# A change to a kernel

A Trainium2 kernel in raw Bass. Each change is traced through the code before it is run; then its result is given, and at the end why.

## The inputs

From the reference program:

~~~python
D_MODEL = 1024
BATCH = 1
SEQ = 128
DEPTH = 2
DEC_BATCH = 1
DEC_SEQ = 512
PAST_LEN = 128
GRID_W = 64
Q_BLOCK = 128
ROPE_BASE = 10000.0
NORM_EPS = 1e-6
HA = 4
DA = 64
HB = 4
NOPE = 64
ROPE_B = 32
VB = 128
Q_LORA = 192
KV_LORA = 128
HC = 8
NC = 64
W_LORA = 64
A_LORA = 64
G_LORA = 128
WKV_LN_EPS = 64e-5
WKV_DECAY_SCALE = 0.606531
HD = 8
PD = 64
G_SSM = 2
NS = 64
CHUNK = 128
D_INNER = HD * PD
CONV_CH = D_INNER + 2 * G_SSM * NS
F_FF = 2816
A_COLS = 3 * HA * 2 * DA
B_COLS = Q_LORA + KV_LORA + ROPE_B
C_COLS = 3 * HC * NC + 2 * W_LORA + 2 * A_LORA + G_LORA
D_COLS = D_INNER + CONV_CH + HD
MIX_WIDTH = HA * 2 * DA + HB * VB
kernel_name = 'hybrid_diffusion_trunk_step'
~~~

The reference program's inputs, by name, type and shape:

~~~text
x_prompt: float32 [1, 128, 1024]
x_sample: float32 [1, 512, 1024]
cache_l0_k: float32 [1, 4, 128, 128]
cache_l0_v: float32 [1, 4, 128, 128]
cache_l0_ckv: float32 [1, 128, 128]
cache_l0_kpe: float32 [1, 128, 32]
state_l1_wkv_fwd: float32 [1, 8, 64, 64]
state_l1_wkv_bwd: float32 [1, 8, 64, 64]
state_l1_ssm_fwd: float32 [1, 8, 64, 64]
state_l1_ssm_bwd: float32 [1, 8, 64, 64]
c: float32 [1, 1024]
c_ctx: float32 [1024]
ada_w_0: float32 [1024, 6144]
ada_b_0: float32 [6144]
norm1_0: float32 [1024]
norm2_0: float32 [1024]
ffn_up_0: float32 [1024, 5632]
ffn_conv_w_0: float32 [3, 5632]
ffn_conv_b_0: float32 [5632]
ffn_down_0: float32 [2816, 1024]
l0_w_in: float32 [1024, 1888]
l0_lambda_q1: float32 [64]
l0_lambda_k1: float32 [64]
l0_lambda_q2: float32 [64]
l0_lambda_k2: float32 [64]
l0_subln: float32 [128]
l0_q_norm: float32 [192]
l0_w_uq: float32 [192, 384]
l0_kv_norm: float32 [128]
l0_w_ukv: float32 [128, 768]
l0_w_out: float32 [1024, 1024]
ada_w_1: float32 [1024, 6144]
ada_b_1: float32 [6144]
norm1_1: float32 [1024]
norm2_1: float32 [1024]
ffn_up_1: float32 [1024, 5632]
ffn_conv_w_1: float32 [3, 5632]
ffn_conv_b_1: float32 [5632]
ffn_down_1: float32 [2816, 1024]
l1_w_in: float32 [1024, 3208]
l1_mu: float32 [1920]
l1_w0: float32 [2, 512]
l1_w2: float32 [2, 64, 512]
l1_a0: float32 [2, 512]
l1_a2: float32 [2, 64, 512]
l1_g2: float32 [128, 512]
l1_k_k: float32 [512]
l1_k_a: float32 [512]
l1_r_k: float32 [8, 64]
l1_ln_w: float32 [512]
l1_ln_b: float32 [512]
l1_conv_w: float32 [3, 768]
l1_conv_b: float32 [768]
l1_A_log: float32 [2, 8]
l1_dt_bias: float32 [2, 8]
l1_D: float32 [2, 8]
l1_gnorm: float32 [512]
l1_w_out: float32 [1024, 1024]
norm_f: float32 [1024]
~~~

## The kernel

This version passes the check below. Parts that the changes do not touch are left out, as marked.

~~~python
import math
from contextlib import ExitStack
import numpy as np
import concourse.bass as bass
from concourse import mybir
F32 = mybir.dt.float32
F32R = mybir.dt.float32r
ALU = mybir.AluOpType
ACT = mybir.ActivationFunctionType
AXX = mybir.AxisListType.X
P = 128
D = 1024
KT = D // P
NL, NP_, NPAST = 512, 128, 128
NT = NL + NP_
NK = NT + NPAST
FF = 2816
FT = FF // P
# ... lines 19 to 21 left out
QK = NOPE + ROPE
HC, NC_ = 8, 64
HD, PD, NS = 8, 64, 64
NCH = NT // P
DEC = 0.606531
EPS = 1e-6
ADA_FIRST = 4
RING = 2
BATCH = (24 - ADA_FIRST) // 2
COND0 = 2 * (BATCH - 1)
SLOT = 4096
SEG = ((0, NL), (NL, NT))
HALF = ((0, NT // 2), (NT // 2, NT))
DT_ROWS = ((0, 0), (8, 0), (16, 0), (32, 1), (40, 1), (48, 1), (64, 0), (96, 1))
def param_columns():
    at, n = {}, 0
# ... lines 38 to 44 left out
        at[name] = n
        n += w
    return at, n
def const_columns():
    at, n = {}, 0
# ... lines 50 to 52 left out
        at[name] = (n, w)
        n += w
    return at, n
def build(nc, t_in, t_out):
# ... lines 57 to 59 left out
    with ctx:
# ... lines 61 to 65 left out
        def bank(b, n=512, p0=0, p1=P):
            return ps_all[p0:p1, 512 * b:512 * b + n]
# ... lines 68 to 84 left out
        small = sb("small", 160)
        cond_b = sb("cond", COND0 + 32 * KT)
        WN = 30528
        work = placed("work", WN)
# ... lines 89 to 104 left out
        def pc(name, i=0, w=1, p0=0, p1=P):
            return par[p0:p1, PC[name] + i:PC[name] + i + w]
# ... lines 107 to 111 left out
        def plan():
            def ada(l, b):
                blocks.append(("ada", kblock(t_in[f"ada_w_{l}"], 512 * b, 512 * b + 512)))
            for l in range(2):
# ... lines 116 to 129 left out
                for b in range(FT // 2):
                    src = up.rearrange("(k p) c -> p k c", p=P)
# ... lines 132 to 138 left out
        for n, (_, parts) in enumerate(blocks):
# ... lines 140 to 143 left out
        def next_block(pe):
            n = used[0]
            used[0] += 1
            _, parts = blocks[n]
# ... lines 148 to 150 left out
        S = {}
        def sg(name):
            if name not in S:
                S[name] = sem(name)
            return S[name]
# ... lines 156 to 162 left out
        class Chain:
            def __init__(self, eng, name):
                self.eng, self.sem, self.n = eng, sg(name), 0
            def __call__(self, ins):
                self.n += 1
                ins.then_inc(self.sem, 1)
                self.eng.wait_ge(self.sem, self.n)
        def mm(pe, out, lhsT, rhs, first=True, last=True):
            return pe.matmul(out, lhsT, rhs, start=first, stop=last)
        def project(pe, pair, lhs, rhs, nk, p1=P, toks=SEG, p0=0, before=None):
# ... lines 173 to 186 left out
        def project_split(pe, pair, wh, wl, xh, xl, nk, before=None, p1=P, toks=HALF, cut=NT // 2):
# ... lines 188 to 266 left out
        def spread(dve, i, half, heads):
# ... lines 268 to 281 left out
        def norm_act(act, shift):
# ... lines 283 to 287 left out
            for t in range(KT):
                act.wait_ge(sg("norm_scaled"), t + 1)
                act.activation(hn(t, 0, NL), hn(t, 0, NL), ACT.Identity, bias=shift(t, 0)).then_inc(sg("hn_ready"), 1)
                act.activation(hn(t, NL, NT), hn(t, NL, NT), ACT.Identity, bias=shift(t, 1)).then_inc(sg("hn_ready"), 1)
# ... lines 292 to 299 left out
        def norm_dve(dve, gain, ch, meanwhile):
            dve.wait_ge(sg("norm_root"), 1)
            ch(dve.reciprocal(root(0, 1), root(0, 1)))
            spread(dve, 0, 2, 1).then_inc(sg("norm_rep"), 1)
# ... lines 304 to 363 left out
        def part_root(act, s, p):
            a, b = PARTS[p]
            act.wait_ge(sg("norm_sum"), part_sem(s, p))
            act.activation(small[:, 110 + a // P:110 + b // P], bank(6 + p, (b - a) // P), ACT.Sqrt, bias=small[:, 16:17],
                           scale=1.0 / D).then_inc(sg("norm_root"), 1)
# ... lines 369 to 373 left out
        def part_spread(dve, s, p, ch):
# ... lines 375 to 378 left out
            dve.tensor_copy(stat[:, NT + a:NT + b].rearrange("p (c x) -> p c x", x=P),
                            r.unsqueeze(2).to_broadcast([P, (b - a) // P, P])).then_inc(sg("norm_rep"), 1)
# ... lines 381 to 420 left out
        def out_w_lo(dve, b, part):
# ... lines 422 to 425 left out
            at = SLOT * (n % RING) + w * part
# ... lines 427 to 532 left out
        tk = area(W0)
# ... lines 534 to 536 left out
        def conv3_dve(dve, acc, psrc, w0, w2, ch, final=None):
# ... lines 538 to 573 left out
        def w_lo_dve(dve, l, f, part, parts):
# ... lines 575 to 578 left out
            at = SLOT * (n % RING) + w * part
# ... lines 580 to 592 left out
        def ffn_pe(pe, l):
            s = 2 * l
            for b in range(FT // 2):
                wh, wl = split_block(pe, l, b)
                def column(n, toks=HALF, before=None):
                    c = 256 * (n % 2) + P * (n // 2 % 2)
                    return project_split(pe, n % 3, lambda k: wh[:, k, c:c + P], lambda k: wl[:, k, c:c + P], xh, xl, KT,
                                         before, toks=toks, cut=up_cut(n))
# ... lines 601 to 604 left out
                if b == 0:
# ... lines 606 to 609 left out
                    column(0, LATE, lambda k: x_ready(pe, s, 1, k)).then_inc(sg("up_prod"), 1)
                    column(1, LATE).then_inc(sg("up_prod"), 1)
                    column(2, LATE).then_inc(sg("up_prod"), 1)
                for n in range(4 * b, 4 * b + 4):
                    if n >= 3:
                        pe.wait_ge(sg("conv_done"), 2 * FT * l + n - 2)
                        column(n).then_inc(sg("up_prod"), 1)
# ... lines 617 to 646 left out
        def ffn_act(act, l, shift):
            for m in range(FT):
                for half in range(2):
# ... lines 650 to 653 left out
                    act.activation(tile(cacc, 2 * (m % 2) + half), spair(n % 3, cut=up_cut(n)), ACT.Identity,
                                   bias=pc(f"ffn_b{l}", half * FT + m), scale=cw(l, 1, half * FT + m))\
# ... lines 656 to 731 left out
        tk = area(W0)
# ... lines 733 to 742 left out
        def rope(dve, x, x_raw, psum, cos, sin, ch, p0=0, p1=P, done=None):
# ... lines 744 to 758 left out
        def m0_w_hi(act, j, part):
# ... lines 760 to 766 left out
            at = SLOT * (i % RING) + w * part
            act.activation(m0_hi[j][:, w * part:w * part + w], ring[:, at:at + w], ACT.Copy).then_inc(sg("in_hi"), 1)
        def m0_w_lo(dve, j, part):
            w = m0_w(j) // 4
            dve.wait_ge(sg("in_hi"), 4 * (j - 1) + part + 1)
            at = SLOT * (m0_block[j] % RING) + w * part
# ... lines 773 to 796 left out
        def mix0_pe(pe):
# ... lines 798 to 825 left out
            for tt in range(5):
# ... lines 827 to 842 left out
                elif tt == 2:
# ... lines 844 to 846 left out
                    mm(pe, bank(5, 2), ones[0:64, :], small[0:64, 26:28]).then_inc(sg("lam_sum"), 1)
# ... lines 848 to 859 left out
        def mix0_act(act):
# ... lines 861 to 864 left out
            for m in range(8):
                act.wait_ge(sg("m0_prod"), n + 1)
                psum = lambda a, b: pair_ap(n % 3, a, b) if m < 4 else spair(n % 3, a, b)
                if m < 4:
                    act.activation(q(m), psum(0, NT), ACT.Copy, scale=DA ** -0.5).then_inc(sg("m0_copied"), 1)
# ... lines 870 to 895 left out
            def squares(k):
# ... lines 897 to 903 left out
            def low_root(k):
                _, mat, scale, eps, _ = low_norms[2][k]
                act.wait_ge(sg("st_sum"), 2 + k)
                act.activation(root(k, 1), bank(6, NCH), ACT.Sqrt, bias=small[:, eps:eps + 1], scale=scale).then_inc(sg("st_root"), 1)
            squares(0)
            for tt in range(5):
# ... lines 910 to 918 left out
                elif tt == 3:
                    act.wait_ge(sg("lam_sum"), 1)
                    act.activation(small[:, 28:30], bank(5, 2), ACT.Exp).then_inc(sg("lam_exp"), 1)
        def mix0_dve(dve, ch):
            lp = par[0:64, PC["lam"]:PC["lam"] + 4].rearrange("p (a b) -> p a b", b=2)
            dve.tensor_tensor(small[0:64, 26:28], lp[:, :, 0], lp[:, :, 1], ALU.mult).then_inc(sg("lam_prod"), 1)
# ... lines 925 to 932 left out
            def roped(m):
                dve.wait_ge(sg("m0_rot"), m + 1)
                if m < 8:
                    src = q(m, 0, NL) if m < 4 else kk_(m - 4, 0, NL)
# ... lines 937 to 941 left out
            def low_spread(k):
                dve.wait_ge(sg("st_root"), k + 1)
                ch(dve.reciprocal(root(k, 1), root(k, 1)))
                spread(dve, k, k % 2, 1).then_inc(sg("st_rep"), 1)
# ... lines 946 to 980 left out
        def att_pe(pe, g):
# ... lines 982 to 1037 left out
            def products(u):
                if 0 <= u < len(units):
                    if g == 1 and u == 0:
                        pe.wait_ge(sg("head_root"), 1)
# ... lines 1042 to 1062 left out
        def att_act(act, g):
# ... lines 1064 to 1066 left out
            def exps(u, s):
# ... lines 1068 to 1076 left out
                act.activation(pb, pair_ap(i % 2, 0, w), ACT.Exp, bias=small[:, c:c + 1],
                               accum_out=small[:, c + 4:c + 5]).then_inc(sg(x + "exp"), 1)
# ... lines 1079 to 1132 left out
        def att_dve(dve, g, ch):
# ... lines 1134 to 1143 left out
            def weigh(u, s):
# ... lines 1145 to 1152 left out
                if s == 0:
                    ins = dve.tensor_scalar(pb, pb, small[:, c + 4:c + 5], None, ALU.mult)
                    ins.then_inc(sg(x + ("half" if g == 0 else "probs")), 1)
                else:
                    pb2 = pr_b[:, (u % 2) * 2 * NT + NT:(u % 2) * 2 * NT + NT + w]
                    ch(dve.tensor_tensor(small[:, c + 4:c + 5], small[:, c + 4:c + 5], small[:, NEGLAM:NEGLAM + 1], ALU.mult))
                    dve.wait_ge(sg(x + "half"), u + 1)
# ... lines 1160 to 1220 left out
        def up0_query_act(act, hd):
            act.wait_ge(sg("u0_prod"), hd + 1)
            act.activation(q_b[0:QK, NT * hd:NT * hd + NT], pair_ap(hd % 2, 0, NT, 0, QK), ACT.Copy,
                           scale=QK ** -0.5).then_inc(sg("u0_copied"), 1)
# ... lines 1225 to 1264 left out
        def up0_act(act):
# ... lines 1266 to 1270 left out
            act.activation(sub_rows, pair_ap(3), ACT.Sqrt, bias=small[:, 16:17], scale=1.0 / P).then_inc(sg("head_root"), 1)
# ... lines 1272 to 1284 left out
        def up0_dve(dve, ch):
# ... lines 1286 to 1293 left out
            dve.wait_ge(sg("head_root"), 1)
            dve.reciprocal(sub_rows, sub_rows).then_inc(sg("sub_spread"), 1)
        CB = WN - 15 * NT - 3 * 512
        tk = area(CB)
        rkv_b, low_b = tk(12 * NT), tk(3 * NT)
        w2s, a2s, g2s = tk(512), tk(512), tk(512)
        r_ = lambda j, a=0, b=NT: tile(rkv_b, j, a, b)
        k_ = lambda j, a=0, b=NT: tile(rkv_b, 4 + j, a, b)
        v_ = lambda j, a=0, b=NT: tile(rkv_b, 8 + j, a, b)
        low = lambda i, a=0, b=NT: tile(low_b, i, a, b)
        tk = area(W0)
# ... lines 1305 to 1310 stand in the diff
        in_block = [n for n, b in enumerate(blocks) if b[0] == "win"][-len(IN_COLS):]
        in_start = {sum(IN_COLS[:q]): q for q in range(len(IN_COLS))}
        in_w = lambda q: KT * (IN_CUTS[q][1] - IN_CUTS[q][0])
        def in_rounded(q):
            if q == 0:
                at = SLOT * (in_block[0] % RING) + SLOT // 2
                return wl_b[:, at:at + in_w(0)]
# ... lines 1318 to 1324 left out
        def in_lo(dve, q):
            i, w = in_block[q], in_w(q)
            dve.wait_ge(sg("in_hi"), 12 + q + 1)
            at = SLOT * (i % RING)
# ... lines 1329 to 1334 left out
        def mix1_pe(pe):
            n = 0
            for q, cols in enumerate(IN_COLS):
# ... lines 1338 to 1342 left out
                def column(m, p1=P, toks=HALF, before=None):
                    c = P * m
                    return project_split(pe, n % 3, lambda k: wh[:, k, c:c + p1], lambda k: wl[:, k, c:c + p1], xh, xl, KT,
                                         before, p1, toks, in_cut(n))
# ... lines 1347 to 1350 left out
                if q == 0:
                    column(0, toks=EARLY, before=first)
                    part_turn(pe, 1, 1)
                    n = 1
                    column(1, toks=EARLY)
                    n = 0
                for m in range(cols):
                    if n >= 3:
                        pe.wait_ge(sg("p1_done"), n - 2)
# ... lines 1360 to 1366 stand in the diff
                        pe.wait_ge(sg("dt_raw"), 1)
                        for a, b in HALF:
                            ins = mm(pe, spair(10 % 3, a, b, 0, 104), dt_sel, dt_raw[:, a:b])
                        ins.then_inc(sg("dt_rows"), 1)
                    for j in KK_AT.get(n - 2, ()):
                        pe.wait_ge(sg("head_sq"), 4 + j + 1)
                        for k in range(NCH):
                            ins = pe.matmul(bank(6)[:, 10 * j + 2 * k:10 * j + 2 * k + 2], tile(sqb, j % 2)[:, P * k:P * k + P], blk2,
# ... lines 1375 to 1380 stand in the diff
            if n < 8:
                return xs_b, n - 4, n - 4
# ... lines 1383 to 1386 left out
            return low_b, n - 23, n - 11
        def p1_taps(n):
            _, _, i = p1_dst(n)
            if n < 10:
                return pc("conv_w", i), pc("conv_w", 6 + i), pc("conv_w", 12 + i), pc("conv_b", i)
            return (small[:, MUH + i:MUH + i + 1], small[:, MU1 + i:MU1 + i + 1], small[:, MUH + i:MUH + i + 1], 0.0)
        CONV_N = [n for n in range(4, 26) if n != 10]
        def softplus_act(act):
            act.wait_ge(sg("sp_abs"), 1)
            act.activation(spa[0:104, :], spa[0:104, :], ACT.Exp, scale=-1.0).then_inc(sg("dt_steps"), 1)
            act.wait_ge(sg("dt_steps"), 2)
            act.activation(spa[0:104, :], spa[0:104, :], ACT.Ln, bias=1.0).then_inc(sg("dt_steps"), 1)
        SILU_N = (4, 5, 6, 7, 8, 9, 0, 1, 2, 3)
        def mix1_act(act):
            act.activation(small[0:56, EXPA:EXPA + 1], pc("A_log", 0, 1, 0, 56), ACT.Exp).then_inc(sg("dt_steps"), 1)
            act.wait_ge(sg("mu_ready"), 1)
            for n in range(26):
# ... lines 1404 to 1410 left out
                buf, t, _ = p1_dst(n)
                _, w1, _, b = p1_taps(n)
                act.activation(tile(buf, t), spair(n % 3), ACT.Identity, bias=b, scale=w1).then_inc(sg("p1_centre"), 1)
# ... lines 1414 to 1418 left out
                if 13 <= n < 13 + len(SILU_N):
                    act.wait_ge(sg("p1_done"), 10)
                    buf, t, _ = p1_dst(SILU_N[n - 13])
                    act.activation(tile(buf, t), tile(buf, t), ACT.Silu).then_inc(sg("p1_silu"), 1)
                for j in KK_AT.get(n, ()):
                    act.wait_ge(sg("dq_ready"), 1)
                    act.wait_ge(sg("p1_done"), 16 + j)
# ... lines 1426 to 1431 stand in the diff
                        .then_inc(sg("head_root"), 1)
        spa, dA, cumA = sqb[:, 0:NT], sqb[:, NT:2 * NT], stat[:, 0:NT]
        def softplus_start_dve(dve):
            dve.scalar_tensor_tensor(spa[0:104, :], dq_b[0:104, :], -1.0, dq_b[0:104, :], ALU.mult, ALU.max).then_inc(sg("sp_abs"), 1)
        def decay_dve(dve, ch):
# ... lines 1437 to 1442 left out
            ch(dve.tensor_scalar(dA[0:56, :], dq_b[0:56, :], small[0:56, EXPA:EXPA + 1], -1.0, ALU.mult, ALU.mult))
# ... lines 1444 to 1447 left out
            ch(dve.tensor_tensor(c3(dq_b, 32, 56), c3(dq_b, 32, 56), c3(cumA, 32, 56)[:, :, P - 1:P].to_broadcast([24, 5, P]),
# ... lines 1449 to 1454 left out
            for p0, p1, c0, sign in ((0, 8, 0, -1.0), (32, 40, 32, -1.0), (64, 72, 0, 1.0), (96, 104, 32, 1.0)):
                ins = dve.tensor_scalar(dt_turn[p0:p1, c0:c0 + 8], ident[p0:p1, p0:p1], sign, None, ALU.mult)
            ins.then_inc(sg("dq_ready"), 1)
        def mix1_dve(dve, ch):
            ch(dve.tensor_scalar(small[:, MUH:MUH + 15], pc("mu", 0, 15), 0.5, None, ALU.mult))
            ch(dve.tensor_scalar(small[:, KA1:KA1 + 4], pc("k_a", 0, 4), -1.0, 1.0, ALU.mult, ALU.add))
            ch(dve.tensor_tensor(small[:, DSUM:DSUM + 4], pc("Dskip", 0, 4), pc("Dskip", 4, 4), ALU.add))
            dve.tensor_scalar(small[:, MU1:MU1 + 15], pc("mu", 0, 15), -1.0, 1.0, ALU.mult, ALU.add).then_inc(sg("mu_ready"), 1)
            ch(dve.memset(dq_b[:, :], 0.0))
# ... lines 1464 to 1469 stand in the diff
                    in_lo(dve, in_start[n] + 1)
                if n < 4:
                    dve.wait_ge(sg("p1_prod"), n + 1)
                    dve.tensor_copy(tile(zg_b, n), spair(n % 3, cut=in_cut(n))).then_inc(sg("p1_done"), 1)
                elif n == 10:
# ... lines 1475 to 1477 left out
                    ins = dve.tensor_scalar(dq_b[0:104, :], spair(n % 3, 0, NT, 0, 104), pc("dt_bias", 0, 1, 0, 104), None, ALU.add)
                    ins.then_inc(sg("p1_done"), 1)
                    dve.wait_ge(sg("p1_done"), n + 1)
                    softplus_start_dve(dve)
                else:
                    c += 1
                    dve.wait_ge(sg("p1_centre"), c)
                    buf, t, _ = p1_dst(n)
                    w0, _, w2, _ = p1_taps(n)
                    conv3_dve(dve, lambda a, b: tile(buf, t, a, b), lambda a, b: spair(n % 3, a, b), w0, w2, ch,
                              sg("p1_done"))
                    if n == 14:
                        decay_dve(dve, ch)
                    if n == 16:
                        ssd_tables_dve(dve, ch)
# ... lines 1493 to 1498 stand in the diff
        tk = area(SSD0 + 2 * 512)
        btok, tokD, de_b = tk(5 * P), tk(5 * 40), tk(16)
# ... lines 1501 to 1503 left out
        tk = area(SSD0 + 2 * IN_W)
        c_reset, c_sel, c_rmask, _, c_gm = tk(NT), tk(6 * P), tk(8), tk(512), tk(2 * P)
        sst = tk(2 * 256)
        SSD_C = SSD0 + 2 * IN_W
        assert SSD_C + NT + 6 * P + 8 + 512 + 2 * P + 512 <= CB
        tk = area(0)
        M_b, _, er_b, ct_b = tk(2 * 1024), tk(2 * 512), tk(2 * 512), tk(2 * 512)
# ... lines 1511 to 1519 left out
        def ssd_expand(dve, i):
            c = EXP_ORDER[i]
            dve.tensor_tensor(exp_r[c][:, :].rearrange("p (r t) -> p r t", t=P),
                              dq_b[:, P * c:P * c + P].unsqueeze(1).to_broadcast([P, 4, P]),
                              c_rmask[:, 0:4].unsqueeze(2).to_broadcast([P, 4, P]), ALU.mult).then_inc(sg("ssd_rows"), 1)
# ... lines 1525 to 1542 left out
        def ssd_prep_act(act):
            for c, (tokens, mixed, _) in enumerate(PREP_BANKS):
# ... lines 1545 to 1549 left out
                if c == 0:
                    act.activation(de_b[:, 0:1], ones[:, 0:1], ACT.Exp)
        def ssd_prep_pe(pe):
# ... lines 1553 to 1563 stand in the diff
                        pe.wait_ge(sg("p1_done"), 26)
                for t in range(4):
                    pe.transpose(bank(tokens)[:, P * t:P * t + P], tile(xs_b, t, P * c, P * c + P), ident[:, :])
# ... lines 1567 to 1630 left out
        def ssd_act(act):
            for u in range(10):
# ... lines 1633 to 1640 left out
                act.activation(er(u), bank(4), ACT.Exp).then_inc(sg("ssd_er"), 1)
# ... lines 1642 to 1645 left out
                for hd in range(8):
                    ins = act.activation(M3[:, hd, :], ps_all[:, 1024 * x + P * hd:1024 * x + P * hd + P], ACT.Exp,
                                         bias=tokD[:, 40 * c + 32 * d + hd:40 * c + 32 * d + hd + 1])
# ... lines 1649 to 1656 stand in the diff
            pool.wait_ge(sg("ssd_tokcp"), 5)
            for u in range(10):
# ... lines 1659 to 1662 left out
                pool.tensor_tensor(by_r(ct_b[:, 512 * x:512 * x + 512]), by_r(er(u)), bc_b[:, NT + P * c:NT + P * c + P].unsqueeze(1).to_broadcast([P, 4, P]),
# ... lines 1664 to 1668 left out
                pool.tensor_tensor(by_head(xde_b, 512 * x), by_head(xtok, 512 * c),
                                   de_b[:, 8 * x:8 * x + 8].unsqueeze(2).to_broadcast([P, 8, 64]), ALU.mult).then_inc(sg("ssd_xde"), 1)
                pool.wait_ge(sg("ssd_xde"), u + 1)
# ... lines 1672 to 1678 stand in the diff
                dve.wait_ge(sg("ssd_de"), u + 1)
                M = M_b[:, 1024 * (u % 2):1024 * (u % 2) + 1024].rearrange("p (g r t) -> p g r t", g=2, r=4)
                dve.tensor_tensor(M, M, gram_b[:, c, :, :].unsqueeze(2).to_broadcast([P, 2, 4, P]), ALU.mult).then_inc(sg("ssd_m"), 1)
# ... lines 1682 to 1705 left out
            for u in range(11):
                if u < 10:
# ... lines 1708 to 1713 stand in the diff
        tk = area(0)
        AR_b, BK_b = tk(2 * (64 + 2 * NT)), tk(3 * NT)
        UV_b, sf_b = tk(4 * NT), tk(512)
# ... lines 1717 to 1723 stand in the diff
        assert 2688 + 3 * NT + 8 * NT + 9 * NT + 3 * 650 + 572 + 2 * P + 13 * 64 <= CB
        assert 2688 + 3 * NT + 8 * NT + 8 * NT + 3 * 650 + 572 + 2 * P + 13 * 64 <= SSD_C + NT + 6 * P + 8 + 512 + 2 * P
# ... lines 1726 to 1728 left out
        en_b, agx_b, km_b = stat[:, 0:650], sqb[:, 0:NT], sqb[:, NT:2 * NT]
        c10 = lambda ap: ap.rearrange("p (c t) -> p c t", c=NC)
# ... lines 1731 to 1735 left out
        one = lambda buf, n: c10(buf[:, NT * (n % 2):NT * (n % 2) + NT])
        X_, XT_ = lambda n: one(X_b, n), lambda n: one(XT_b, n)
        V_, W_, RP_, PH_, ZP_ = c10(V_b), c10(W_b), c10(RP_b), c10(PH_b), c10(ZP_b)
        en65, ep65, sw65 = c10(en_b), c10(cum_b), c10(swx_b)
# ... lines 1740 to 1747 left out
        BESIDE = (
            (("lora", 1, 0), ("uw", -1, 0), ("uw", -1, 1)), (("lora", 1, 1),), (), (("uw", -1, 2), ("scan", 1, 0)),
            (("phi", -1, 0), ("phi", -1, 1), ("z", -1, 0)), (("phi", -1, 2), ("prod", 1, 0), ("z", -1, 1)),
            (("chain", -1, 0), ("prod", 1, 1), ("yi", -1, 0), ("prod", 1, 2), ("yi", -1, 1), ("chain", -1, 1)), (("vt", 1, 0),),
            (("prod", 1, 3), ("prod", 1, 4)), (("chain", -1, 2), ("vt", 1, 1)), (("atok", 1, 0),),
            (("vt", 1, 2), ("gram", 1, 0), ("chain", -1, 3)), (("gram", 1, 1),), (("chain", -1, 4),),
            (("gram", 1, 2), ("chain", -1, 5)), (("atok", 1, 1), ("lkv", 1, 0), ("chain", -1, 6)),
            (("bktok", 1, 0), ("lkv", 1, 1)), (("chain", -1, 7), ("bktok", 1, 1)), (("x0", 1, 0), ("chain", -1, 8)),
            (("x0", 1, 1), ("ye", -1, 0), ("ye", -1, 1)))
        TURNED = (0, "scan", 1, 2, 3)
        ONCE = {1: (("sums", 0, 0),), 4: (("spread", 1, 0),), 6: (("turn", 1, 0),), 7: (("turn", 1, 1), ("spread", 2, 0)),
# ... lines 1759 to 1767 stand in the diff
                [("yi", n, 0), ("yi", n, 1)] + [("chain", n, i) for i in range(9)] + [("ye", n, 0), ("ye", n, 1)]
        def wkv_order():
            yield from wkv_first()
            for n in range(JOBS):
                for slot, beside in enumerate(BESIDE):
# ... lines 1773 to 1776 left out
                    for kind, to, i in beside:
                        if 0 <= n + to < JOBS:
                            if kind != "vt" or (n + to) % 2 == 0:
# ... lines 1780 to 1794 left out
        def claim(pe, kind, n, i, x=0):
            u = piece_use[kind, n, i][x]
            if u >= 3:
                pe.wait_ge(read_sem(4 + u % 3), u // 3)
# ... lines 1799 to 1805 stand in the diff
            for kind, n, i in wkv_order():
                j, d = n // 2, n % 2
                if kind == "sums":
                    to = claim(pe, kind, n, i)
                    pe.wait_ge(sg("head_sq"), 4 + 4 + 1)
                    for t in range(4):
                        for c in range(NCH):
# ... lines 1813 to 1815 left out
                elif kind == "turn":
                    pe.wait_ge(sg("wkv_spread"), n + 1)
# ... lines 1818 to 1822 left out
                elif kind == "lora":
# ... lines 1824 to 1826 left out
                    ins.then_inc(sg("wkv_lora"), 1)
# ... lines 1828 to 1846 left out
                elif kind == "vt":
                    to = claim(pe, kind, n, i)
                    for w in range(4 * i, min(4 * i + 4, 11)):
                        at = (8 + j) * NT + 64 * (w - 1)
                        ins = pe.transpose(bank(to)[:, P * (w - 4 * i):P * (w - 4 * i) + P], work[:, CB + at:CB + at + P], ident[:, :])
                    ins.then_inc(sg("wkv_vt"), 1)
                elif kind == "atok":
# ... lines 1854 to 1857 left out
                    for c in range(c0, c1):
                        for e in range(2):
                            p0, p1 = ROWS[e]
                            at = 1344 * (n % 2) + 64 + P * c - 64 * e
# ... lines 1862 to 1864 left out
                elif kind == "lkv":
                    if i == 0:
                        pe.wait_ge(*evacuated("gram", n, 2, 1))
                        if d == 0:
                            pe.wait_ge(*evacuated("vt", n, 2))
# ... lines 1870 to 1917 left out
                elif kind == "uw":
# ... lines 1919 to 1921 left out
                    for half in range(2):
                        pe.wait_ge(*evacuated("atok", n, half, 1))
# ... lines 1924 to 1929 left out
                elif kind == "phi":
                    pe.wait_ge(*evacuated("uw", n, i))
                    for half in range(2):
                        pe.wait_ge(*evacuated("bktok", n, half, 1))
# ... lines 1934 to 1949 left out
                elif kind == "chain":
                    c, _ = chain_steps(d)[0][i]
# ... lines 1952 to 1978 left out
        def wkv_act(act):
            act.wait_ge(sg("wkv_half"), 1)
            for kind, n, i in wkv_order():
                j, d = n // 2, n % 2
                half = lambda x=0: bank(bank_of(kind, n, i, x), 320).rearrange("p (c t) -> p c t", c=5)
# ... lines 1984 to 1991 left out
                elif kind == "lora":
                    act.wait_ge(sg("wkv_lora"), 2 * n + i + 1)
                    done(act.activation(sw65[:, 5 * i:5 * i + 5, 1:65], half(), ACT.Tanh,
                                        bias=hb_b[:, 4 * d + j:4 * d + j + 1], scale=0.5))
                    done(act.activation(c10(agx_b)[:, 5 * i:5 * i + 5, :], half(1), ACT.Tanh,
                                        bias=hb_b[:, 8 + 4 * d + j:9 + 4 * d + j], scale=0.5), 1)
                elif kind == "scan":
                    act.wait_ge(sg("wkv_scan"), n + 1)
                    act.activation(en_b[:, :], cum_b[:, :], ACT.Exp, scale=-0.5 * DEC)
                    act.activation(cum_b[:, :], cum_b[:, :], ACT.Exp, scale=0.5 * DEC).then_inc(sg("wkv_exp"), 1)
# ... lines 2002 to 2009 left out
                elif kind == "vt":
                    act.wait_ge(sg("wkv_vt"), 3 * j + i + 1)
                    w0, w1 = 4 * i, min(4 * i + 4, 11)
# ... lines 2013 to 2022 left out
                elif kind == "lkv":
                    act.wait_ge(sg("wkv_lkv"), 2 * n + i + 1)
                    c0, c1 = HALF5[i]
                    done(act.activation(RH(n)[:, c0:c1, 0, :], half(), ACT.Copy))
                elif kind == "x0":
                    act.wait_ge(sg("wkv_x0"), 2 * n + i + 1)
                    c0, c1 = HALF5[i]
                    done(act.activation(X_(n)[:, c0:c1, :], half(), ACT.Copy))
                elif kind == "uw":
# ... lines 2032 to 2035 left out
                    for e in range(2):
                        p0, p1 = ROWS[e]
# ... lines 2038 to 2054 stand in the diff
                j, d = n // 2, n % 2
                kk3, r3, ag3, km3 = c10(merged(j)), c10(r_(j)), c10(agx_b), c10(km_b)
                psum = lambda w, k, x=0: bank(bank_of(kind, n, i, x), w * k).rearrange("p (c t) -> p c t", t=w)
                done = lambda ins, x=0: ins.then_inc(read_sem(bank_of(kind, n, i, x)), 1)
                if kind == "spread":
                    if TURNED[n] == "scan":
                        dve.wait_ge(*evacuated("sums", 0, 0))
                        ch(dve.reciprocal(root(0, 1), root(0, 1)))
                        dve.tensor_copy(spread_of(n).rearrange("p (c x) -> p c x", c=NCH),
                                        root(0, 1).unsqueeze(2).to_broadcast([P, NCH, P])).then_inc(sg("wkv_spread"), 1)
                    else:
                        at = KK_ROOT + 10 * TURNED[n]
                        r = small[:, at:at + 10].rearrange("p (c e) -> p c e", c=NCH)
                        dve.tensor_copy(spread_of(n).rearrange("p (c e x) -> p c e x", c=NCH, e=2),
                                        r.unsqueeze(3).to_broadcast([P, NCH, 2, 64])).then_inc(sg("wkv_spread"), 1)
                elif kind == "turn":
# ... lines 2071 to 2077 left out
                    else:
                        t = TURNED[n]
                        ins = dve.scalar_tensor_tensor(merged(t, P * c0, P * c1), k_(t, P * c0, P * c1), pc("k_k", t), factor,
                                                       ALU.mult, ALU.mult)
                    done(ins)
                elif kind == "scan":
                    dve.wait_ge(sg("wkv_sw"), 2 * n + 2)
                    dve.tensor_tensor_scan(cum_b[:, :], c_reset2[:, :], swx_b[:, :], 0.0, ALU.mult, ALU.add)\
                        .then_inc(sg("wkv_scan"), 1)
                elif kind == "prod":
                    up, dn = (slice(1, 65), slice(0, 64))
                    fall_r, fall_a, rise = (en65[:, :, up], en65[:, :, dn], ep65[:, :, up]) if d == 0 else \
                        (ep65[:, :, dn], ep65[:, :, up], en65[:, :, dn])
                    if i == 0:
                        if d == 0:
                            dve.wait_ge(*evacuated("turn", TURNED.index(j), 1))
                        dve.wait_ge(sg("wkv_km"), n + 1)
                        dve.scalar_tensor_tensor(agx_b[:, :], agx_b[:, :], 1.0, merged(j), ALU.add, ALU.mult).then_inc(sg("wkv_ag"), 1)
                    elif i == 1:
                        dve.wait_ge(sg("wkv_ag"), n + 1)
                        dve.wait_ge(sg("wkv_exp"), n + 1)
# ... lines 2099 to 2173 left out
                            ins = dve.tensor_tensor(to, to, bank(bank_of(kind, n, i))[:, 64 * (a - c0):64 * (b - c0)], ALU.add)
                    done(ins)
# ... lines 2176 to 2182 stand in the diff
                    pool.wait_ge(*evacuated("lora", n, i))
                    sw = sw65[:, 5 * i:5 * i + 5, 1:65]
                    pool.tensor_scalar(sw, sw, 1.0, None, ALU.add).then_inc(sg("wkv_sw"), 1)
                    pool.wait_ge(sg("wkv_sw"), 2 * n + i + 1)
                    if i == 1:
                        pool.wait_ge(*evacuated("lora", n, 1, 1))
                        if n >= 1:
                            pool.wait_ge(sg("wkv_prod"), n)
                        pl(pool.tensor_scalar(km_b[:, :], agx_b[:, :], hb_b[:, 16 + j:17 + j], hb_b[:, 20 + j:21 + j], ALU.mult, ALU.add))
                        pool.tensor_tensor(km_b[:, :], km_b[:, :], k_(j), ALU.mult).then_inc(sg("wkv_km"), 1)
                        pool.wait_ge(sg("wkv_km"), n + 1)
                elif kind == "gram" and i == 2:
                    pool.wait_ge(*evacuated("gram", n, 2, 1))
                    for e in range(2):
                        p0, p1 = ROWS[e]
                        pl(pool.tensor_tensor(XT_(n)[p0:p1], G_(n)[p0:p1, :, e, 0:64],
                                              wlev(d, 0)[p0:p1].unsqueeze(1).to_broadcast([64, NC, 64]), ALU.mult))
                    pool.tensor_tensor(XT_(n), XT_(n), c_id64[:, :].unsqueeze(1).to_broadcast([P, NC, 64]), ALU.add)\
                        .then_inc(sg("wkv_xt0"), 1)
                    pool.wait_ge(sg("wkv_xt0"), n + 1)
                elif kind == "vcopy":
                    pool.wait_ge(*evacuated("vt", n - 1, 2))
# ... lines 2205 to 2213 left out
        tk = area(0)
# ... lines 2215 to 2218 left out
        def post_pe(pe):
# ... lines 2220 to 2244 left out
            def turn(j):
# ... lines 2246 to 2286 left out
        def post_dve(dve, ch):
# ... lines 2288 to 2294 left out
            for j in range(4):
                dve.wait_ge(sg("st_root"), st0[j] + 1)
                ch(dve.reciprocal(root(st0[j], 2), root(st0[j], 2)))
                spread(dve, st0[j], st0[j] % 2, 2).then_inc(sg("st_rep"), 1)
                dve.wait_ge(sg("st_turned"), st0[j] + 1)
                dve.scalar_tensor_tensor(merged(j), merged(j), pc("ln_w", j), pair_ap(3), ALU.mult, ALU.mult).then_inc(sg("st_used"), 1)
# ... lines 2301 to 2310 left out
        def _(pe):
# ... lines 2312 to 2342 left out
        def _(act):
# ... lines 2344 to 2372 left out
        def _(dve):
# ... lines 2374 to 2421 left out
        def _(pool):
            con = t_in["const"]
            cs = lambda name, p0=0, p1=P: con[p0:p1, CC[name][0]:CC[name][0] + CC[name][1]]
            def store(dst, src):
                pool.dma_start(dst, src).then_inc(sg("stored"), 16)
# ... lines 2427 to 2432 left out
            for dst, src in ((blk[:, :], cs("blk")), (cosA, cs("cosA")), (sinA, cs("sinA")), (cosB, cs("cosB")), (sinB, cs("sinB")), (rotA, cs("rotA")), (rotB, cs("rotB")),
# ... lines 2434 to 2437 left out
                pool.dma_start(dst, src).then_inc(sg("m0_loaded"), 16)
# ... lines 2439 to 2450 left out
            for dst, src in ((c_reset, cs("reset")), (c_sel, cs("sel6")), (c_rmask, cs("rmask")), (c_gm, cs("gmask")),
                             (sst, t_in["ssm0"])):
                pool.dma_start(dst, src).then_inc(sg("ssd_loaded"), 16)
            for dst, src in ((w2s, t_in["l1_w2"].rearrange("i r n -> (i r) n")), (a2s, t_in["l1_a2"].rearrange("i r n -> (i r) n")),
# ... lines 2455 to 2460 stand in the diff
            store(t_out["ssm"], sst)
            assert SCAN_STORED == 16 * outs[0]
# ... lines 2463 to 2475 left out
        def _(sp):
            for n, (_, parts) in enumerate(blocks):
# ... lines 2478 to 2481 left out
                for src, kt, c0, width, row in parts:
                    dst = ring[:, (n % RING) * SLOT:(n % RING) * SLOT + kt * row].rearrange("p (k c) -> p k c", k=kt)
                    sp.dma_start(dst[:, :, c0:c0 + width], src).then_inc(full[n % RING], 16)
def pack_columns(v):
    return np.ascontiguousarray(np.asarray(v).reshape(-1, P).T)
def shape_constants():
    at, n = const_columns()
# ... lines 2489 to 2544 left out
def lay_out(inp):
    f = {k: np.asarray(v) for k, v in inp.items()}
    at, n = param_columns()
# ... lines 2548 to 2572 left out
    small = np.zeros((P, 2), np.float32)
# ... lines 2574 to 2615 left out
~~~

## The check

Each version is built for the chip and then run in the instruction-level simulator with its race detector on. The run must end, and the outputs must be finite and agree with the reference within bounds. A version can fail by a data race, a semaphore race, a deadlock, NaN or inf, wrong values, a read of memory that it has not written, or a refusal by the build. The simulator fills memory that was never written with NaN and refuses most reads of bytes that still belong to an earlier tile.

## Change 1, to the kernel above

~~~diff
--- before.py
+++ after.py
@@ -1305,6 +1305,7 @@
         zg_b, xs_b, bc_b, dq_b = tk(4 * NT), tk(4 * NT), tk(2 * NT), tk(NT)
         SSD0 = W0 + 11 * NT
         KK_ROOT, MUH, MU1, DSUM, KA1, EXPA = 24, 64, 79, 94, 98, 102
+        hb_b = small[:, 130:154]
         IN_W = KT * 264
         wi_b = rounded("w_in_hi", "work", SSD0, 2 * IN_W)
         IN_COLS = (2, 2, 2, 2, 3, 2, 2, 2, 2, 2, 2, 2, 1)
@@ -1360,7 +1361,8 @@
                     if n < 2:
                         ins = column(m, toks=LATE, before=(lambda k: x_ready(pe, 1, 1, k)) if n == 0 else None)
                     else:
-                        ins = column(m, 8 if n == 10 else P)
+                        ins = column(m, 8 if n == 10 else P,
+                                     before=(lambda k: first_lora(pe, 0) if k == 5 else None) if n == 25 else None)
                     ins.then_inc(sg("p1_prod"), 1)
                     n += 1
                     if n == 12:
@@ -1375,6 +1377,32 @@
                                             start=j == 0 and k == 0, stop=True, skip_group_check=True)
                         ins.then_inc(sg("head_sum"), 1)
                 released.append((sg("p1_prod"), n))
+        def first_lora(pe, i):
+            if i == 0:
+                pe.wait_ge(sg("head_root"), 2)
+                pe.wait_ge(sg("low_ready"), 1)
+                pe.wait_ge(sg("p1_done"), 25)
+            else:
+                pe.wait_ge(sg("low_ready"), 3)
+            for to, w, src, (p0, p1) in ((6, w2s, 0, (0, 64)), (7, a2s, NT, (64, P))):
+                ins = mm(pe, bank(to, 320), w[p0:p1, 0:P], low_b[p0:p1, src + 320 * i:src + 320 * i + 320])
+            ins.then_inc(sg("wkv_lora"), 1)
+        def first_bend(act, i):
+            act.wait_ge(sg("wkv_lora"), i + 1)
+            half = lambda b: bank(b, 320).rearrange("p (c t) -> p c t", c=5)
+            act.activation(sw65[:, 5 * i:5 * i + 5, 1:65], half(6), ACT.Tanh, bias=hb_b[:, 0:1], scale=0.5)\
+                .then_inc(sg("low_ready"), 1)
+            act.activation(c10(agx_b)[:, 5 * i:5 * i + 5, :], half(7), ACT.Tanh, bias=hb_b[:, 8:9], scale=0.5)\
+                .then_inc(sg("low_ready"), 1)
+        def first_sum_pool(pool, pl):
+            for i in range(2):
+                pool.wait_ge(sg("low_ready"), 2 + 2 * i)
+                sw = sw65[:, 5 * i:5 * i + 5, 1:65]
+                pool.tensor_scalar(sw, sw, 1.0, None, ALU.add).then_inc(sg("wkv_sw"), 1)
+            pool.wait_ge(sg("low_ready"), 5)
+            pl(pool.tensor_scalar(km_b[:, :], agx_b[:, :], hb_b[:, 16:17], hb_b[:, 20:21], ALU.mult, ALU.add))
+            pool.tensor_tensor(km_b[:, :], km_b[:, :], k_(0), ALU.mult).then_inc(sg("wkv_km"), 1)
+            pool.wait_ge(sg("wkv_km"), 1)
         def p1_dst(n):
             if n < 4:
                 return zg_b, n, None
@@ -1426,6 +1454,13 @@
                     if j >= 2:
                         act.wait_ge(sg("head_sum"), 1 + j - 1)
                     act.activation(tile(sqb, j % 2), k_(j), ACT.Square, scale=pc("k_k", j)).then_inc(sg("head_sq"), 1)
+                if n == 24:
+                    act.wait_ge(sg("wkv_half"), 1)
+                    act.wait_ge(sg("p1_done"), 24)
+                    act.activation(low(0), low(0), ACT.Tanh).then_inc(sg("low_ready"), 1)
+                    first_bend(act, 0)
+                if n == 25:
+                    first_bend(act, 1)
                 if n == 23:
                     act.wait_ge(sg("head_sum"), 1 + 4)
                     act.activation(small[:, KK_ROOT:KK_ROOT + 40], bank(6, 40), ACT.Sqrt, bias=small[:, 17:18])\
@@ -1464,6 +1499,10 @@
             ch(dve.memset(dt_sel, 0.0))
             for row, _ in DT_ROWS:
                 ch(dve.tensor_copy(dt_sel[:, row:row + 8], ident[0:8, 0:8]))
+            for at, name in ((0, "w0"), (8, "a0")):
+                ch(dve.tensor_scalar(hb_b[:, at:at + 8], pc(name, 0, 8), 0.5, None, ALU.mult))
+            ch(dve.tensor_scalar(hb_b[:, 16:20], pc("k_a", 0, 4), 0.5, None, ALU.mult))
+            dve.tensor_scalar(hb_b[:, 20:24], pc("k_a", 0, 4), -0.5, 1.0, ALU.mult, ALU.add).then_inc(sg("wkv_half"), 1)
             c = 0
             for n in range(26):
                 if n in in_start and in_start[n] + 1 < len(IN_COLS):
@@ -1493,6 +1532,7 @@
                     if 17 <= n < 22:
                         ssd_expand(dve, n - 17)
                     if n == 24:
+                        ch(dve.memset(sw65[:, :, 0], 0.0))
                         dve.wait_ge(sg("head_root"), 2)
                         dve.reciprocal(small[:, KK_ROOT:KK_ROOT + 40], small[:, KK_ROOT:KK_ROOT + 40])
             dve.wait_ge(sg("p1_done"), 26)
@@ -1553,11 +1593,12 @@
             pe.wait_ge(sg("dq_ready"), 1)
             pe.wait_ge(sg("dt_steps"), 4)
             pe.wait_ge(sg("p1_silu"), 10)
+            first_lora(pe, 1)
             for c, (tokens, mixed, second) in enumerate(PREP_BANKS):
                 if c == 0:
                     pe.wait_ge(sg("p1_done"), 25)
                 elif c == 1:
-                    pe.wait_ge(sg("head_root"), 2)
+                    pe.wait_ge(sg("low_ready"), 5)
                 else:
                     pe.wait_ge(sg("ssd_tokcp"), c - 1)
                     if c == 2:
@@ -1649,8 +1690,11 @@
                 ins.then_inc(sg("ssd_exp"), 1)
                 act.wait_ge(sg("ssd_exp"), u + 1)
                 act.activation(de_b[:, 8 * x:8 * x + 8], M3[:, :, end], ACT.Copy).then_inc(sg("ssd_de"), 1)
+                if u == 7:
+                    act.wait_ge(sg("wkv_scan"), 1)
+                    act.activation(en_b[:, :], cum_b[:, :], ACT.Exp, scale=-0.5 * DEC)
+                    act.activation(cum_b[:, :], cum_b[:, :], ACT.Exp, scale=0.5 * DEC).then_inc(sg("wkv_exp"), 1)
             act.wait_ge(sg("p1_done"), 26)
-            act.activation(low(0), low(0), ACT.Tanh)
             act.activation(low(2), low(2), ACT.Tanh, scale=0.5).then_inc(sg("low_ready"), 1)
         def ssd_pool(pool, loads):
             by_head = lambda b, o: b[:, o:o + 512].rearrange("p (h t) -> p h t", t=64)
@@ -1672,7 +1716,7 @@
                 if 1 <= u <= len(loads):
                     pool.wait_ge(sg("ssd_tok"), 5)
                     pool.wait_ge(sg("ssd_skip"), 4)
-                    pool.dma_start(*loads[u - 1]).then_inc(sg("wkv_loaded"), 16)
+                    pool.dma_start(*loads[u - 1]).then_inc(sg("reset_loaded" if u == 1 else "wkv_loaded"), 16)
         def ssd_dve(dve, ch):
             def weigh(u):
                 d, c = UNITS[u]
@@ -1708,6 +1752,16 @@
                     weigh(u)
                 if u >= 1:
                     back(u - 1)
+                if u == 5:
+                    dve.wait_ge(sg("reset_loaded"), 16)
+                    dve.wait_ge(sg("wkv_sw"), 2)
+                    dve.tensor_tensor_scan(cum_b[:, :], c_reset2[:, :], swx_b[:, :], 0.0, ALU.mult, ALU.add)\
+                        .then_inc(sg("wkv_scan"), 1)
+                if u == 7:
+                    dve.wait_ge(sg("wkv_scan"), 1)
+                    r = small[:, KK_ROOT:KK_ROOT + 10].rearrange("p (c e) -> p c e", c=NCH)
+                    dve.tensor_copy(spread_of(0).rearrange("p (c e x) -> p c e x", c=NCH, e=2),
+                                    r.unsqueeze(3).to_broadcast([P, NCH, 2, 64])).then_inc(sg("wkv_spread"), 1)
             dve.wait_ge(sg("ssd_state"), 10)
         NC, CL, JOBS = NT // 64, 64, 8
         GSZ = NC * 2 * 192
@@ -1717,7 +1771,7 @@
         assert 2688 + 3 * NT + 4 * NT + 512 >= W0 + 4 * NT
         c_reset2, c_wmask, c_wlev, c_id64 = tk(650), tk(2 * P), tk(12 * 64), tk(64)
         assert 2688 + 3 * NT + 4 * NT + 512 + 650 + 2 * P + 13 * 64 <= W0 + 8 * NT
-        pv_b, hb_b = tk(36), tk(24)
+        pv_b, _ = tk(36), tk(24)
         RH_b, X_b, XT_b = tk(4 * NT), tk(2 * NT), tk(2 * NT)
         cum_b, swx_b = tk(650), tk(650)
         V_b, W_b, RP_b, PH_b, ZP_b = tk(NT), tk(NT), tk(NT), tk(NT), tk(NT)
@@ -1759,9 +1813,9 @@
                 9: (("turn", 2, 0), ("turn", 2, 1), ("spread", 3, 0)), 11: (("turn", 3, 0), ("turn", 3, 1), ("spread", 4, 0)),
                 13: (("turn", 4, 0), ("turn", 4, 1))}
         def wkv_first():
-            return [("lora", 0, 0), ("lora", 0, 1), ("spread", 0, 0), ("turn", 0, 0), ("turn", 0, 1), ("scan", 0, 0), ("squares", 0, 0)] + \
+            return [("turn", 0, 0), ("turn", 0, 1)] + [("vt", 0, i) for i in range(3)] + [("squares", 0, 0)] + \
                 [("prod", 0, i) for i in range(5)] + \
-                [("gram", 0, i) for i in range(3)] + [("bktok", 0, 0), ("bktok", 0, 1)] + [("vt", 0, i) for i in range(3)] + \
+                [("gram", 0, i) for i in range(3)] + [("bktok", 0, 0), ("bktok", 0, 1)] + \
                 [("atok", 0, 0), ("atok", 0, 1), ("lkv", 0, 0), ("lkv", 0, 1), ("x0", 0, 0), ("x0", 0, 1)]
         def wkv_last(n):
             return [("uw", n, q) for q in range(3)] + [("phi", n, q) for q in range(3)] + [("z", n, 0), ("z", n, 1)] + \
@@ -1799,7 +1853,7 @@
             return 4 + u % 3
         VX = lambda g: bank(2 * g, 320).rearrange("p (c t) -> p c t", c=5)
         TT = lambda g: bank(2 * g + 1, 320).rearrange("p (c t) -> p c t", c=5)
-        spread_of = lambda q: (X_b, XT_b)[q % 2][:, NT:2 * NT]
+        spread_of = lambda q: (X_b, XT_b)[q % 2][:, NT:2 * NT] if q else swx_b[:, 0:NT]
         square_of = lambda t: (RH_b, UV_b)[t // 2][:, 2 * NT + NT * (t % 2):3 * NT + NT * (t % 2)]
         TURN3 = ((0, 3), (3, 5))
         def wkv_pe(pe):
@@ -2038,17 +2092,12 @@
                         ins = act.activation(UV(n)[p0:p1, c0:c1, e, :], uw[p0:p1, :, 0:64], ACT.Copy)
                     done(ins)
         def wkv_dve(dve, ch):
-            for at, name in ((0, "w0"), (8, "a0")):
-                ch(dve.tensor_scalar(hb_b[:, at:at + 8], pc(name, 0, 8), 0.5, None, ALU.mult))
-            ch(dve.tensor_scalar(hb_b[:, 16:20], pc("k_a", 0, 4), 0.5, None, ALU.mult))
-            dve.tensor_scalar(hb_b[:, 20:24], pc("k_a", 0, 4), -0.5, 1.0, ALU.mult, ALU.add).then_inc(sg("wkv_half"), 1)
-            dve.wait_ge(sg("low_ready"), 1)
+            dve.wait_ge(sg("low_ready"), 6)
             ch(dve.tensor_scalar(low(2), low(2), 0.5, 0.5, ALU.mult, ALU.add))
             ch(dve.memset(pv_b[:, :], 1.0))
-            ch(dve.memset(sw65[:, :, 0], 0.0))
             for at in (0, 1344):
                 ch(dve.memset(AR_b[:, at:at + 64], 0.0))
-            dve.wait_ge(sg("wkv_loaded"), 16 * 5)
+            dve.wait_ge(sg("wkv_loaded"), 16 * 4)
             many = lambda ap, k: ap.unsqueeze(1).to_broadcast([P, k, ap.shape[1]])
             links = 0
             for kind, n, i in wkv_order():
@@ -2176,7 +2225,8 @@
             dve.wait_ge(sg("wkv_s"), 10 * JOBS)
         def wkv_pool(pool):
             pl = Chain(pool, "pool_chain")
-            pool.wait_ge(sg("wkv_loaded"), 16 * 5)
+            pl.n = 1
+            pool.wait_ge(sg("wkv_loaded"), 16 * 4)
             for kind, n, i in wkv_order():
                 j, d = n // 2, n % 2
                 if kind == "lora":
@@ -2455,6 +2505,7 @@
                              (g2s, t_in["l1_g2"])):
                 pool.dma_start(dst, src).then_inc(sg("lora_loaded"), 16)
             pool.wait_ge(sg("lora_loaded"), 48)
+            first_sum_pool(pool, Chain(pool, "pool_chain"))
             ssd_pool(pool, ((c_reset2, cs("reset65")), (c_wmask, cs("wmask")), (c_wlev, cs("wlev")), (c_id64, cs("id64")),
                             (s0_b, t_in["wkv0"])))
             leave_phase(pool, POOL_)
~~~

### Trace

1. Hunks in order.
- `hb_b` becomes `small[:, 130:154]`.
- Column 25 gets `before` = `first_lora(pe, 0)` at k == 5.
- New `first_lora`, `first_bend` and `first_sum_pool` touch banks 6 and 7, `sw65` (a view of `swx_b`), `agx_b`, `km_b`, and `wkv_lora`, `low_ready`, `wkv_sw`, `wkv_km`.
- `mix1_act` calls the bends at n = 24 and 25.
- `mix1_dve` fills `hb_b` and increments `wkv_half`; at n = 24 it zeroes `sw65[:, :, 0]`.
- `ssd_prep_pe` runs `first_lora(pe, 1)`; c == 1 waits `low_ready` 5.
- `ssd_act` does job 0's exponentials at u = 7 and loses the `low(0)` Tanh.
- `ssd_pool`'s first load signals `reset_loaded`.
- `ssd_dve` runs job 0's scan at u = 5 and its spread at u = 7.
- `pv_b, _` keeps the layout.
- `wkv_first` drops lora, spread and scan of job 0 and moves vt.
- `spread_of(0)` becomes `swx_b[:, 0:NT]`.
- `wkv_dve` loses the `hb_b` fills and the `sw65` memset; its load waits become 16 * 4.
- `wkv_pool` sets `pl.n = 1`, and the pool body calls `first_sum_pool`.

2. `low_ready` values. All increments come from ACT: Tanh of `low(0)` gives 1, `first_bend(0)` gives 2 and 3, `first_bend(1)` gives 4 and 5, `low(2)` gives 6. Pool waits 2 and 4 before the two `sw` adds and 5 before `km_b`; DVE waits 6 before rescaling `low(2)`. Every wait names the producer's own count, so the numbering holds.

3. Can the early lora deadlock? PE in column 25 waits `head_root` 2, `low_ready` 1 and `p1_done` 25. `p1_done` 25 is conv 24, fed by ACT's centre 24, which needs column 24 only. ACT's Tanh waits `p1_done` 24 and `wkv_half`, both earlier. `first_bend(1)` at n = 25 needs `first_lora(pe, 1)`, placed after waits on `dq_ready`, `dt_steps` 4 and `p1_silu` 10, which earlier columns satisfy. No cycle in the printed lines. Whether `project_split` calls `before` once per k stands in lines left out.

4. Banks 6 and 7. The `head_sum` group in bank 6 is read by the Sqrt that increments `head_root` to 2, and `first_lora(0)` waits for it. Columns use pairs 0 to 2, banks 0 to 5, so the interrupted accumulation group in pair 25 % 3 = 1 is in other banks, and `first_mm` clears bits only in its own bank. The second half waits `low_ready` 3, after both reads. For c == 1 the new wait of 5 covers the last reads. `PREP_BANKS` is not printed.

5. Where is `swx_b`? From area(0): AR 2688, BK to 4608, UV to 7168, sf to 7680, constants to 9418, pv and spare to 9478, RH to 12038, X to 13318, XT to 14598, `cum_b` to 15248, `swx_b` to 15898. The asserts bound W0 between 4498 and 5120, so SSD0 is 11538 to 12160, and these buffers fall in the second slot of `wi_b`, length 2112. Does column 25 still read that slot? Block 11 ends with column 24, and the memset follows conv 24, hence `p1_prod` 25. Which slot q = 12 takes is in lines left out, as are the SSD buffers of lines 1501 to 1503. Open, with no fault shown.

6. Scan of job 0. The memset zeroes columns 0, 65, ..., 585 of `swx_b`; ACT fills 1:65 of each group; Pool adds 1 to 1:65; DVE waits `reset_loaded` 16 and `wkv_sw` 2. `wkv_sw` 2 follows both adds, and the memset is earlier on DVE behind `ch`. The scan therefore reads zeros in column 0 of each group. ACT at u = 7 waits `wkv_scan` 1; DVE raised it at u = 5 without needing ACT's u = 7. Job 0's cumulative sums are right.

7. Spread of job 0. After `wkv_scan` 1, DVE writes `spread_of(0)`, now `swx_b[:, 0:NT]`, that is columns 0 to 639, with the reciprocal head norms. Reading job 0's turn from there is fine: PE's turn waits `wkv_spread` 1. But what else lived in columns 0 to 639? Column 0 of each group c sits at 65c: 0, 65, 130, ..., 585. All ten zeros are overwritten.

8. Who restores them before job 1? Job n = 1, lora halves: ACT writes `sw65[:, 5 * i:5 * i + 5, 1:65]`, leaving column 0 alone. Pool's `sw` is again `1:65`. The scan of job 1 reads `swx_b[:, :]`, all 650 columns. The only memset, `ch(dve.memset(sw65[:, :, 0], 0.0))`, is deleted from `wkv_dve`, and its replacement ran once at n = 24, before the spread. The unprinted lines of the wkv loops are unchanged by the diff and came from a version where nothing dirtied these columns. So jobs 1 to 7 scan with a reciprocal norm at the head of each 64-token chunk instead of 0.

9. Does the offset cancel? With e the stale value, each `cum` in a chunk, column 0 included, rises by e. `en_b` is scaled by exp(-0.5 * DEC * e), `ep` by its inverse. Products of a fall and a rise inside one chunk cancel it. For d == 0 (jobs 2, 4, 6), `fall_r` and `fall_a` come from `en65` alone, so what they take from the state carried into a chunk gets an extra factor below 1 with nothing rising against it. With a norm of about 8, e is 0.125 and the factor about 0.96, at every chunk. The values are finite and per channel, so no NaN follows.

10. Is there a race first? The turn reads `swx_b` on DVE before prod of job 0; ACT's lora 1 follows x0 of job 0, which depends on those products. The overwrite is ordered. `pl.n = 1` matches the one chained increment in `first_sum_pool`. `wkv_loaded` now receives four increments of 16 and the waits ask 64.

11. `hb_b` in `small` ends at 154 of 160; columns named in print (16, 17, 24 to 63, 64 to 102, 110 to 114) miss it. Other names for 130 to 153 are not printed.

12. Weighing: the lost zeros of `swx_b` are met on every schedule from job 1 on. The hidden slot choice and `before` calls are only possibilities. The forecast is a run that ends with finite outputs, wrong in the second layer's recurrent mixer and everything after it.

Verdict before the run: it gives wrong values (chance of passing: 6 in 100).

### Result

The version failed with a data race.

~~~text
RaceCondition: Single-core race (core 0)
READ(work) without proper synchronization with prior op WRITE(work) that updates lora_loaded to 16, but this READ only waited on lora_loaded >= 0. The prior op is SDMA packets on SWDGE queue 0 (qPoolDynamic) engines 0,1,2,3,4,5,6,7,8,9,10,11,12,13,14,15 (#28 on engine 0).
Prior Instruction I-21649 :  PL DMACopy out=[dt.float32@work_set+28992:[[30528, 128], [1, 512]]] in=[dt.float32@in_l1_w2_set:[[512, 128], [1, 512]]] queue=qPoolDynamic mode=Copy oob_is_err=True cce_op=AluOpType.bypass single_packet=False ant_dge_precooked=False  update:S[lora_loaded]+=16
Current Instruction I-6644 :  PE Matmult wait:S[p1_done]>=25 out=[dt.float32@ps_set+3072:[[4096, 128], [1, 320]]] in=[dt.float32@work_set+27072:[[30528, 64], [1, 320]], dt.float32@work_set+28992:[[30528, 64], [1, 128]]] start_tensor_calc=True stop_tensor_calc=True tile_size=(64, 128) tile_position=(0, 0) 
~~~

## Trying a fix

The message pairs two instructions. The Pool copy of `l1_w2` writes `w2s` at work column 28992, which is CB + 15 * NT with CB = 19392, and raises `lora_loaded` to 16. The PE matmul reads that column with `low_b` at 27072 into bank 6, having waited for none of that count. The change's call `first_lora(pe, 0)` in column 25 brings this about: its waits on `head_root`, `low_ready` and `p1_done` come from ACT and DVE, while only Pool waits `lora_loaded` 48. `a2s` has the same gap. A repair needs PE to wait for all 48, since shares of three copies can mix; placed in `first_lora` it covers both halves. Separately, step 8 holds: `spread_of(0)` destroys the ten zeros, so they must be restored after turn 0 and before job 1's scan.

~~~diff
--- before.py
+++ after.py
@@ -1380,4 +1380,5 @@
         def first_lora(pe, i):
             if i == 0:
+                pe.wait_ge(sg("lora_loaded"), 48)
                 pe.wait_ge(sg("head_root"), 2)
                 pe.wait_ge(sg("low_ready"), 1)
@@ -2141,4 +2142,6 @@
                         if d == 0:
                             dve.wait_ge(*evacuated("turn", TURNED.index(j), 1))
+                        if n == 0:
+                            ch(dve.memset(sw65[:, :, 0], 0.0))
                         dve.wait_ge(sg("wkv_km"), n + 1)
                         dve.scalar_tensor_tensor(agx_b[:, :], agx_b[:, :], 1.0, merged(j), ALU.add, ALU.mult).then_inc(sg("wkv_ag"), 1)
~~~

The wait for 48 puts both weight reads after all three copies, and the failing run had already issued the reported copy before the matmul, so a deadlock is unlikely. The memset follows turn 0's evacuation on DVE, hence PE's reads of the spread, and precedes job 1's scan on the same engine; ACT's lora writes touch other columns. No space is added. The main risk is another overlap or ordering fault in left-out SSD buffers that the first race hid. Chance of passing: 72 in 100.

The patched version passed the check.

The run confirms both edits together: the wait of 48 cures the reported race, and the build, the run and the values pass, though the patched version was not run on a chip. The memset was not tested alone. The count includes `g2s`, which `first_lora` does not read, but no smaller count proves `w2s` and `a2s` landed. The change's early work all stays. That only Pool waits `lora_loaded` holds for the printed lines; the rest was a guess.

## Why change 1 failed

The rule is in the Trainium skill's page "DMA: Bandwidth & Descriptors": on a DMA's semaphore only the full completion count means that all its data has landed, and here PE's read had no ordered wait for it.

In the passing kernel job 0's lora ran in the wkv phase. Pool's `ssd_pool` work follows its wait of 48, so the order likely reached PE through that work; the joining waits are not printed.

A second rule concerns the zeros: a buffer whose fixed columns are set once may be borrowed only if they are set again before the next read that needs them. Before the change `spread_of(0)` was in `X_b`, and nothing printed wrote column 0 of the groups in `swx_b` after the memset in `wkv_dve`.

On a chip. The race is real there too: nothing holds PE until the weights have landed, so it may multiply stale bytes.

The trace in hindsight. No step visited the loads of `w2s` and `a2s`. Step 3 listed the waits of `first_lora` and tested them only for deadlock; step 10 asked about a race but looked only at `swx_b`, the Pool chain count and `wkv_loaded`, so step 12's forecast of a run that ends was false. Step 10 also puts the turn's read of `swx_b` on DVE. The printed wait for `wkv_spread` in the turn is PE's, and DVE's turn ends with the release of a bank, so the read is likely PE's; the lines that would show it are left out. It was assumed that weights loaded by Pool were ready for PE.

The fault of steps 7 and 8 stands in the printed code: the spread overwrites the zeros and job 1 scans all 650 columns. No run showed it by itself, since the race was reported first. The patched version restores the zeros after turn 0 and passed.

Step 5 miscounts the lower bound: the assert that ends in `W0 + 8 * NT` gives W0 from 4298, not 4498, and the printed assert against `SSD_C` is tighter, with SSD0 from 12050 and so W0 from 5010. Its conclusion holds for `cum_b` and `swx_b`: with SSD0 from 12050 to 12160 the second `wi_b` slot starts by 14272 and ends no earlier than 16274, so 14598 to 15898 lies inside it.

To carry over. When a consumer of DMA-loaded data moves earlier, list each operand's load and find a wait on the consumer's engine, direct or through another engine's increments, that covers its full count. Finding one certain wrong value does not replace that check.
